# A change to a kernel

A Trainium2 kernel in raw Bass. Each change is traced through the code before it is run; then its result is given, and at the end why.

## The inputs

From the reference program:

~~~python
D_MODEL = 1024
BATCH = 1
SEQ = 256
DEPTH = 2
N_MIXERS = 4
PLE_DIM = 256
ALPHA = (2 * DEPTH) ** 0.25
BETA_INIT = (8 * DEPTH) ** -0.25
LN_EPS = 1e-5
GM_CHUNK = 128
GM_WIDTH = 2 * D_MODEL
GM_GROUPS = 8
FOX_HEADS = 16
FOX_HEAD_DIM = D_MODEL // FOX_HEADS
FOX_BLOCK = 128
GDN_HEADS = 8
GDN_DK = 128
GDN_DV = 128
GDN_CONV = 4
GDN_CHUNK = 64
SSD_INNER = 2 * D_MODEL
SSD_HEAD_DIM = 64
SSD_HEADS = SSD_INNER // SSD_HEAD_DIM
SSD_GROUPS = 4
SSD_STATE = 128
SSD_CONV = 4
SSD_CHUNK = 64
D_FF = 3584
N_EXPERTS = 8
TOP_K = 2
N_LAYERS_PER_MIXER = tuple((DEPTH - m + N_MIXERS - 1) // N_MIXERS for m in range(N_MIXERS))
N_DENSE = (DEPTH + 1) // 2
N_MOE = DEPTH // 2
kernel_name = "hybrid_interleaved_gmlp_fox_gdn_ssd_moe"
~~~

The reference program's inputs, by name, type and shape:

~~~text
x: float32 [1, 256, 1024]
p: float32 [2, 1, 256, 256]
ln_g: float32 [2, 2, 1024]
ln_b: float32 [2, 2, 1024]
gm_w_in: float32 [1, 1024, 4096]
gm_b_in: float32 [1, 4096]
gm_ln_g: float32 [1, 2048]
gm_ln_b: float32 [1, 2048]
gm_w_s: float32 [1, 8, 128, 128]
gm_b_s: float32 [1, 8, 128]
gm_w_out: float32 [1, 2048, 1024]
fox_w_in: float32 [1, 1024, 3088]
fox_b_f: float32 [1, 16]
fox_w_out: float32 [1, 1024, 1024]
gdn_w_in: float32 [0, 1024, 4112]
gdn_conv_w: float32 [0, 4, 3072]
gdn_a_log: float32 [0, 8]
gdn_dt_bias: float32 [0, 8]
gdn_norm_g: float32 [0, 128]
gdn_w_out: float32 [0, 1024, 1024]
ssd_w_in: float32 [0, 1024, 5152]
ssd_conv_w: float32 [0, 4, 3072]
ssd_conv_b: float32 [0, 3072]
ssd_dt_bias: float32 [0, 32]
ssd_a_log: float32 [0, 32]
ssd_d: float32 [0, 32]
ssd_norm_g: float32 [0, 2048]
ssd_w_out: float32 [0, 2048, 1024]
ffn_w_gate: float32 [1, 1024, 3584]
ffn_w_up: float32 [1, 1024, 3584]
ffn_w_down: float32 [1, 3584, 1024]
moe_w_router: float32 [1, 1024, 8]
moe_w_gate: float32 [1, 8, 1024, 3584]
moe_w_up: float32 [1, 8, 1024, 3584]
moe_w_down: float32 [1, 8, 3584, 1024]
ple_w_gate: float32 [2, 1024, 1024]
ple_b_gate: float32 [2, 1024]
ple_w_proj: float32 [2, 256, 1024]
~~~

## The kernel

This version passes the check below. Parts that the changes do not touch are left out, as marked.

~~~python
from contextlib import ExitStack
import concourse.bass as bass
from concourse import mybir
F32 = mybir.dt.float32
F32R = mybir.dt.float32r
BF16 = mybir.dt.bfloat16
I32 = mybir.dt.int32
ALU = mybir.AluOpType
ACT = mybir.ActivationFunctionType
AX = mybir.AxisListType.X
P = 128
W = 512
RAW = 6
SPL = 3
RING = 16
PANEL = 1792
CAP = 96
# ... lines 18 to 21 left out
def build_trunk(nc, x, p, ln_g, ln_b, gm_w_in, gm_b_in, gm_ln_g, gm_ln_b, gm_w_s, gm_b_s, gm_w_out,
                fox_w_in, fox_b_f, fox_w_out, ffn_w_gate, ffn_w_up, ffn_w_down,
                moe_w_router, moe_w_gate, moe_w_up, moe_w_down, ple_w_gate, ple_b_gate, ple_w_proj, out):
    _, S, D = x.shape
# ... lines 26 to 28 left out
    KD = D // P
# ... lines 30 to 36 left out
    NE = moe_w_router.shape[2]
    NJ = F // W
    ALPHA = float((2 * DEPTH) ** 0.25)
    assert T == 2 and D == 2 * W and F % W == 0 and GW == 4 * W and GC * 2 == W and PD == 2 * P
    assert gm_w_s.shape[2] == P and S == 2 * P
# ... lines 42 to 51 left out
    G_PROJ = G_FOUT + D // (2 * P)
    G_MOE = G_PROJ + 1
    NPAN = F // PANEL
    QTR = PANEL // 4
    CH = PANEL // P
    SLOT = PANEL
    X_BLK = 24
    N_RING = NE * NPAN * X_BLK
    CYC = N_RING // RING
    ROUNDS = -(-S // CAP)
    NQ = CAP * 4
    assert N_RING % RING == 0 and F % PANEL == 0 and QTR == CH * G3 and RING * SLOT == (RAW + 2 * SPL + 2) * 4 * W
    assert ROUNDS * CAP >= S and CAP == 3 * G3
    BIG = NE - FEW
    assert CUT == 2 * G3
# ... lines 67 to 83 left out
    assert len(ORDER) == NE * NPAN and FINISHED[-1] == NE - 1
# ... lines 85 to 91 left out
    NGX = 2 + 2 * KD
# ... lines 93 to 110 left out
    def at(name, shape, dt, offset=None):
# ... lines 112 to 114 left out
        if offset is None:
# ... lines 116 to 122 left out
    ring, _ = at("ring", [P, RING, SLOT], F32, ring_at)
    raw_at = cursor[0]
    raw = keep("raw", [P, RAW, 4, W])
    split = keep("split", [P, SPL, 2, 4, W], F32R)
    split1, _ = at("split1", [P, SPL + 1, 2, 4, W], F32R, raw_at + (RAW - 2) * 4 * 4 * W)
# ... lines 128 to 140 left out
    assert nxt <= end_a
# ... lines 142 to 148 left out
    assert nxt <= end_a
    y_out, _ = at("y_out", [P, 2, 3 * 2 * P], F32, par_b_at)
    table = nc.dram_tensor("expert_rows", (TABLE + 1, D), F32)
# ... lines 152 to 195 left out
    assert iota_nxt[0] <= iota_at + 4 * P
# ... lines 197 to 212 left out
    assert w_nxt <= wf_at + 3 * 4 * KD * H
# ... lines 214 to 224 left out
    row_i = keep("row_i", [P, 2, T], I32)
    ph = (cursor[0] + LINE - 1) // LINE * LINE
    u, nxt = at("u", [P, T, GW], F32, ph)
    v, nxt = at("v", [P, T, GW], F32, nxt)
    ws_raw, _ = at("ws_raw", [P, GG, P], F32, ph)
    ws_t, end = at("ws_t", [P, GG, P], F32, nxt)
    acc, nxt = at("acc", [P, T, D], F32, ph)
    xh, _ = at("xh", [P, T, D], F32R, ph)
    bth, nxt = at("bth", [P, 4, S], F32R, nxt)
    btl, nxt = at("btl", [P, 4, S], F32R, nxt)
    ptl1, _ = at("ptl1", [P, PD // P, S], F32R, nxt + 4 * W)
    sg, nxt = at("sg", [P, T, W], F32, nxt)
    hb, nxt = at("hb", [P, T, W], F32, nxt)
    per_layer = nxt
    spare, _ = at("spare", [P, 2, 4, W], F32R, ph + 4 * T * D)
    assert ph + 4 * T * D + 4 * 8 * W == per_layer
    end = max(end, nxt)
    xt, nxt = at("xt", [P, 2, KD, NQ], F32, ph + 4 * T * D)
    rows_in, _ = at("rows_in", [P, 3, D], F32, ph + 4 * T * D)
    m_bt_last, y_nxt = at("m_bt_last", [P, 3, CH, G3], F32, ph + 4 * T * D + 4 * KD * NQ)
    y_last, y_nxt = at("y_last", [P, D], F32, y_nxt)
    assert y_nxt <= nxt
    m_sg, m_nxt = at("m_sg", [P, 3, QTR], F32, nxt)
    end = max(end, m_nxt)
    pn0, nxt = at("pn0", [P, T, PD], F32, per_layer)
    pth, nxt = at("pth", [P, PD // P, S], F32R, nxt)
    ptl, nxt = at("ptl", [P, PD // P, S], F32R, nxt)
    turned_hb, _ = at("turned_hb", [P, 4, S], F32, nxt)
    bth2, half_pp = at("bth2", [P, 4, S], F32R, nxt)
    btl2, _ = at("btl2", [P, 4, S], F32R, half_pp)
    pp0, nxt = at("pp0", [P, T, D], F32, nxt)
    end = max(end, nxt)
    sig = acc
    q_nat, nxt = at("q_nat", [P, T, H, FA], F32, ph)
    k_nat, nxt = at("k_nat", [P, T, H, FA], F32, nxt)
    v_nat, nxt = at("v_nat", [P, T, D], F32, nxt)
    qk_t, nxt = at("qk_t", [P, 2, 2 * S], F32, nxt)
    prob, nxt = at("prob", [P, 3, 3 * P], F32, nxt)
    prob_t, nxt = at("prob_t", [P, 2, 3 * P], F32, nxt)
    nmax = at("nmax", [P, 2, T], F32, nxt)[0]
    rsum = at("rsum", [P, 3, T], F32, nxt + 32)[0]
    rinv = at("rinv", [P, 3, T], F32, nxt + 64)[0]
    end = max(end, nxt + 96)
    assert end <= nc.sbuf_usable_end, (end, nc.sbuf_usable_end)
    ps = [nc.alloc_psum_tensor(f"ps{i}", [P, W], F32) for i in range(8)]
# ... lines 270 to 276 stand in the diff
                    gb=sem(f"gate_biased{i}"), gs=sem(f"gate_sigmoid{i}"))
               for i in range(2)]
    x_landed = [sem(f"x_landed{i}") for i in range(2 * T)]
    chunk_landed = [sem(f"chunk_landed{i}") for i in range(6)]
    chunk_hi = sem("chunk_hi")
    chunk_lo = sem("chunk_lo")
    ws_landed = sem("ws_landed")
    b_in_landed = [sem(f"b_in_landed{i}") for i in range(3)]
    bank_full = sem("bank_full")
    sum_read = sem("sum_read")
    gln_landed = sem("gln_landed")
    bs_landed = sem("bs_landed")
    ln0_landed = sem("ln0_landed")
    ln1_landed = sem("ln1_landed")
    pleb_landed = sem("pleb_landed")
    pn_landed = [sem("pn0_landed"), sem("pn1_landed")]
    wf_landed = sem("wf_landed")
    bf_landed = sem("bf_landed")
    wr_landed = sem("wr_landed")
    out_landed = sem("out_landed")
    const_step = sem("const_step")
    const_ready = sem("const_ready")
    ws_tp = sem("ws_tp")
    ws_copied = sem("ws_copied")
    ws_masked = sem("ws_masked")
    gm_biased = sem("gm_biased")
    gm_gelu = sem("gm_gelu")
    v_normed = sem("v_normed")
    sv_full = sem("sv_full")
    mixed = sem("mixed")
    acc_init = sem("acc_init")
    silu_done = sem("silu_done")
    hid_ready = sem("hid_ready")
    hb_turned = sem("hb_turned")
    hb_hi = sem("hb_hi")
    hb_lo = sem("hb_lo")
    down_hi = sem("down_hi")
    down_lo = sem("down_lo")
    spare_hi = sem("spare_hi")
    part_full = sem("part_full")
    part_added = sem("part_added")
    small_split = sem("small_split")
    small_full = sem("small_full")
    small_copied = sem("small_copied")
    f_full = sem("f_full")
    f_exp = sem("f_exp")
    f_abs = sem("f_abs")
    f_log = sem("f_log")
    f_logf = sem("f_logf")
    c_full = sem("c_full")
    qk_ready = sem("qk_ready")
    fin_copied = sem("fin_copied")
    at_qk = sem("at_qk")
    at_qkc = sem("at_qkc")
    at_log = sem("at_log")
    at_max = sem("at_max")
    at_exp = sem("at_exp")
    at_pt = sem("at_pt")
    at_ptc = sem("at_ptc")
    at_o = sem("at_o")
    at_norm = sem("at_norm")
    at_ohi = sem("at_ohi")
    at_olo = sem("at_olo")
    lg_full = sem("lg_full")
    gap_ready = sem("gap_ready")
    gap_exp = sem("gap_exp")
    mem_ready = sem("mem_ready")
    rank_full = sem("rank_full")
    placed = sem("placed")
    route_ready = sem("route_ready")
    xh_ready = sem("xh_ready")
    xl_ready = sem("xl_ready")
    sel_ready = sem("sel_ready")
    st_full = sem("st_full")
    st_copied = sem("st_copied")
    every_ready = sem("every_ready")
    gx_full = sem("gx_full")
# ... lines 354 to 359 stand in the diff
    zero_made = sem("zero_made")
    zero_stored = sem("zero_stored")
    rows_ready = sem("rows_ready")
    rows_landed = [sem(f"rows_landed{i}") for i in range(3)]
    rows_added = sem("rows_added")
    last_low = sem("last_low")
    last_high = sem("last_high")
    e_silu = sem("e_silu")
    e_hid = sem("e_hid")
    last_full = sem("last_full")
    last_gate = sem("last_gate")
    proj_copied = sem("proj_copied")
    dve_step = sem("dve_step")
    dve_step2 = sem("dve_step2")
    def cols(w, n0, half):
        return w[half * 4 * P:(half + 1) * 4 * P, bass.ds(n0, W)].rearrange("(c p) n -> p c n", p=P)
    def rows(w, k0):
        return w[bass.ds(k0, 2 * P), :].rearrange("(c p) n -> p c n", p=P)
    def flat(t):
        return t.rearrange("p (c t) n -> p c (t n)", c=2)
    def o_chunk(p, which):
        if p < KD // 2:
            return (oth, otl)[which][:, p, :]
        return (hth, htl)[which][:, p, :]
    H_NORM3 = 6 * T
    NB = NE * NPAN
    def gu_at(b):
        return X_BLK * b - 8 if b else 0
    def down_at(b):
        return X_BLK * b + 32 if b < NB - 1 else N_RING - 8
    def rows_used(c):
        return ((c + 1) * D - 1) // SLOT + 1
    def rows_freed(c):
        return (c + 1) * D // SLOT if c < CH - 1 else 8
    def last_slot(end):
        return (end - ring_at - 1) // (4 * SLOT)
    def used_last(end):
        return G_MOE + N_RING - RING + last_slot(end) + 1
    USED_MOE = G_MOE + N_RING
    USED_ALL = G_MOE + ROUNDS * N_RING
    RAW_END = [ring_at + (i + 1) * 4 * 4 * W for i in range(RAW)]
    SPLIT_END = [RAW_END[-1] + (i + 1) * 2 * 4 * 4 * W for i in range(SPL)]
    SPLIT1_END = [RAW_END[-1]] + SPLIT_END
    whole = ExitStack()
    block = whole.enter_context(nc.Block())
    @block.sync
    def _(sp):
        g = [0]
        def load(src, by_rows=False):
            n = g[0]
            g[0] += 1
            slot = n % RAW
            if n >= RAW:
                sp.wait_ge(streams[0]["lo"], n - RAW + 1)
            dst = flat(raw[:, slot]) if by_rows else raw[:, slot]
            sp.dma_start(dst, src).then_inc(raw_landed[slot], 16)
        for i, nb in enumerate(GIN_ORDER):
            for half in range(2):
                if i == 0:
                    for m in range(T):
                        part = slice(half * W, (half + 1) * W)
                        sp.dma_start(h[:, m, part], x[0, m * P:(m + 1) * P, part])\
                            .then_inc(x_landed[half * T + m], 16)
                if i == 0:
                    g[0] += 1
                    for c in range(4):
                        k = 4 * half + c
                        sp.dma_start(raw[:, half, c, :], gm_w_in[0, k * P:(k + 1) * P, nb * W:(nb + 1) * W])\
                            .then_inc(raw_landed[half] if c == 3 else chunk_landed[3 * half + c], 16)
                else:
                    load(cols(gm_w_in[0], nb * W, half))
        for k in range(GW // (2 * P)):
            load(rows(gm_w_out[0], k * 2 * P), True)
        def block_loads(first, g0, gate, up, j, skip=0):
            for n in range(skip, 4):
                wait_load(g0 + n, first + n, cols((gate, up)[n // 2], j * W, n % 2))
        def wait_load(gv, gs, src, by_rows=False):
            slot = gs % RAW
            sp.wait_ge(streams[0]["lo"], gv - RAW + 1)
            dst = flat(raw[:, slot]) if by_rows else raw[:, slot]
            sp.dma_start(dst, src).then_inc(raw_landed[slot], 16)
        def swiglu_loads(first, g0, gate, up, down, headed=False):
            block_loads(first, g0, gate, up, 0, 2 if headed else 0)
            with sp.Fori(1, NJ) as j:
                gj = sp.snap(g0 + 4 + (j - 1) * G_BLK)
                block_loads(first + 4, gj, gate, up, j)
                for k in range(2):
                    wait_load(gj + 4 + k, first + 8 + k, rows(down, (j - 1) * W + k * 2 * P), True)
            for k in range(2):
                n = G_BLK * NJ - 2 + k
                wait_load(g0 + n, first + n, rows(down, (NJ - 1) * W + k * 2 * P), True)
        swiglu_loads(G_FFN, G_FFN, ffn_w_gate[0], ffn_w_up[0], ffn_w_down[0])
        g[0] = G_PLE
        load(rows(ple_w_proj[0], 0), True)
        for nb in range(2):
            for half in range(2):
                load(cols(ple_w_gate[0], nb * W, half))
        for nb in range(N_FIN):
            for half in range(2):
                load(cols(fox_w_in[0], FIN_COLS[nb] * W, half))
        for k in range(D // (2 * P)):
            load(rows(fox_w_out[0], k * 2 * P), True)
        load(rows(ple_w_proj[1], 0), True)
        expert_of = {}
        def find_experts():
            for e in range(1, NE):
                expert_of[e] = sp.value_load(expert_i[0:1, e:e + 1], min_val=0, max_val=NE - 1)
        def expert_cols(w, e, j, k):
            part = w[0, 0:1] if e == 0 else w[0, bass.ds(expert_of[e], 1)]
            return part[:, k * P:(k + 1) * P, j * PANEL:(j + 1) * PANEL].rearrange("e p n -> p e n")
# ... lines 470 to 476 stand in the diff
                e, j = ORDER[b]
                for k in range(2 * KD):
# ... lines 479 to 487 stand in the diff
                    if start < RAW_END[g % RAW] and end > RAW_END[g % RAW] - 4 * 4 * W]
            if held:
                sp.wait_ge(streams[0]["lo"], max(held) + 1)
            held = [g for g in range(G_MOE - SPL, G_MOE)
                    if start < SPLIT_END[g % SPL] and end > SPLIT_END[g % SPL] - 2 * 4 * 4 * W]
            if held:
                sp.wait_ge(streams[0]["used"], max(held) + 1)
            if end > SPLIT_END[-1]:
                sp.wait_ge(lg_full, T)
# ... lines 497 to 504 stand in the diff
                find_experts()
        sp.wait_ge(route_ready, 1)
        with sp.If(sp.value_load(cnt_i[0:1, 0:1], min_val=0, max_val=S + CAP - CUT) > CAP):
# ... lines 508 to 520 stand in the diff
                for i in range(pieces):
                    sp.wait_ge(streams[1]["h"], 2 * T + 1 + 2 * m + nb + i)
                    part = slice(nb * W + i * (W // pieces), nb * W + (i + 1) * (W // pieces))
                    sp.dma_start(out[0, m * P:(m + 1) * P, part], h[:, m, part]).then_inc(out_landed, 16)
        sp.wait_ge(out_landed, 16 * (2 * T + 1))
    @block.gpsimd
    def _(pool):
        step = [0]
        def seq(ins):
            step[0] += 1
            ins.then_inc(const_step, 1)
            pool.wait_ge(const_step, step[0])
        def bcast(dst, src, s):
            pool.dma_start(dst, src.partition_broadcast(P)).then_inc(s, 16)
        seq(pool.memset(ident[:, :], 0.0))
        seq(pool.affine_select(out=ident[:, :], in_=ident[:, :], compare_op=ALU.not_equal, fill=1.0, base=0,
                               pattern=[[-1, P]], channel_multiplier=1))
        seq(pool.memset(ones[:, :], 1.0))
        seq(pool.affine_select(out=upper[:, :], in_=ones[:, :], compare_op=ALU.is_ge, fill=0.0, base=0,
                               pattern=[[1, P]], channel_multiplier=-1))
        seq(pool.memset(mask_f[:, :], 0.0))
        seq(pool.affine_select(out=mask_f[:, :], in_=mask_f[:, :], compare_op=ALU.is_ge, fill=-1e30, base=0,
                               pattern=[[-1, P]], channel_multiplier=1))
        seq(pool.tensor_copy(mask[:, :], mask_f[:, :]))
        seq(pool.tensor_copy(upper_b[:, :], upper[:, :]))
        seq(pool.tensor_copy(ones_b[:, :], ones[:, :]))
        seq(pool.tensor_copy(ident_b[:, :], ident[:, :]))
        seq(pool.iota(iota_i[:, :], pattern=[[1, P]], base=1, channel_multiplier=0))
        seq(pool.tensor_copy(iota[:, :], iota_i[:, :]))
        seq(pool.iota(prio_i[:, :], pattern=[[-1, NE]], base=NE, channel_multiplier=0))
        seq(pool.tensor_copy(prio[:, :], prio_i[:, :]))
        seq(pool.tensor_copy(tie[:, :], prio_i[:, :]))
        seq(pool.tensor_scalar(number[:, :], prio[:, :], -1.0, float(NE), ALU.mult, ALU.add))
        seq(pool.memset(tie[:, 0:1], float(16 * S)))
        seq(pool.memset(short_by[:, 0:BIG], 0.0))
        pool.memset(short_by[:, BIG:NE], float(CAP - CUT)).then_inc(const_ready, 1)
        pool.wait_ge(streams[0]["hi"], 1)
        bcast(b_in[:, GW:GW + W], gm_b_in[0, GW:GW + W], b_in_landed[0])
        pool.wait_ge(streams[0]["hi"], 2)
        pool.dma_start(ws_raw[:, :, :], gm_w_s[0].rearrange("g t s -> t g s")).then_inc(ws_landed, 16)
        pool.wait_ge(streams[0]["hi"], 3)
        bcast(b_in[:, GW + W:2 * GW], gm_b_in[0, GW + W:2 * GW], b_in_landed[1])
        pool.wait_ge(streams[0]["hi"], 5)
        bcast(b_in[:, 0:GW], gm_b_in[0, 0:GW], b_in_landed[2])
        for i, src in enumerate((gm_ln_g, gm_ln_b)):
            bcast(par_b[:, 2 * i:2 * i + 2, :].rearrange("p a d -> p (a d)"), src[0], gln_landed)
# ... lines 567 to 578 left out
                bcast(dst[:, 2 * n, :], ln_g[layer, n], s)
                bcast(dst[:, 2 * n + 1, :], ln_b[layer, n], s)
        pool.wait_ge(gm_biased, 2 * N_GIN)
        norms(ln0, 0, ln0_landed)
        pool.wait_ge(mixed, 2 * T * 2)
        norms(par_b, 1, ln1_landed)
        def gate_rest(n):
            pool.wait_ge(streams[1]["hi"], n + 1)
            pool.tensor_tensor(split1[:, n, 1], raw[:, n], split1[:, n, 0].bitcast(F32), ALU.subtract)\
                .then_inc(streams[1]["lo"], 1)
        pool.wait_ge(streams[0]["used"], G_FFN)
        pool.dma_start(pn0[:, :, :], p[0, 0].rearrange("(m p) n -> p m n", p=P)).then_inc(pn_landed[0], 16)
        pool.wait_ge(streams[0]["h"], 4 * T)
        pool.dma_start(pn1[:, :, :], p[1, 0].rearrange("(m p) n -> p m n", p=P)).then_inc(pn_landed[1], 16)
        pool.wait_ge(rows_ready, 1)
        pool.memset(zeros[0:4, :], 0.0).then_inc(zero_made, 1)
        pool.wait_ge(zero_made, 1)
        pool.dma_start(table[0:1, :].rearrange("o (a n) -> (o a) n", a=4), zeros[0:4, :])\
            .then_inc(zero_stored, 16)
        def gather_rows(first, rows):
            for i in range(2 * T):
                if i == 3:
                    pool.wait_ge(rows_added, first + 1)
                pool.indirect_dma_start(rows_in[:, i % 3, :], None, table[0:rows, :],
                                        bass.IndirectOffsetOnAxis(ap=row_i[:, i // T, i % T:i % T + 1], axis=0))\
                    .then_inc(rows_landed[i % 3], 16)
        pool.wait_ge(zero_stored, 16)
        for b in range(2):
            pool.wait_ge(y_stored[b], 32 * (4 - b))
        gather_rows(0, 1 + ROWS - CUT)
        pool.wait_ge(route_ready, 1)
        with pool.If(pool.value_load(cnt_i[0:1, 0:1], min_val=0, max_val=S + CAP - CUT) > CAP):
            pool.wait_ge(rows_ready, 2)
            for b in range(2):
                pool.wait_ge(y_stored[b], 32 * (4 * ROUNDS - b))
            gather_rows(2 * T, 1 + TABLE - CUT)
        for n in range(4):
            gate_rest(n)
    @block.scalar
    def _(act):
        s0 = streams[0]
        def round_hi(g, times=1):
            slot, ss = g % RAW, g % SPL
            act.wait_ge(raw_landed[slot], 16 * (g // RAW + 1))
            if g >= SPL:
# ... lines 624 to 630 stand in the diff
            act.wait_ge(raw_landed[gs % RAW], rv * 16)
            act.wait_ge(s0["used"], gv - SPL + 1)
            nc.scalar.copy(split[:, gs % SPL, 0], raw[:, gs % RAW]).then_inc(s0["hi"], 1)
        nt = [0, 0]
        def tp_hi(dst, n=W, which=0):
            st = streams[which]
            act.wait_ge(st["tp"], nt[which] + 1)
            bank = ps[6 + nt[which] % 2]
            nc.scalar.copy(dst, bank[:, 0:n].rearrange("p (c t) -> p c t", t=P)).then_inc(st["tp_hi"], 1)
            nt[which] += 1
        def stream_t(dst, q, m):
            return dst[:, 4 * q:4 * q + 4, m * P:(m + 1) * P]
        def ln_sqrt(k, which=0, m=slice(None)):
            act.wait_ge(streams[which]["var"], k)
            nc.scalar.activation(std[:, m], var[:, m], ACT.Sqrt).then_inc(streams[which]["std"], 1)
        def stream_hi(which=0):
            for q in range(2):
                for m in range(T):
                    tp_hi(stream_t(hth, q, m), W, which)
        def norm_sqrt(k, m, which=0):
            ln_sqrt((0 if which else 1 + (k - 1) * T) + m + 1, which, slice(m, m + 1))
        def tile_hi(m, which=0):
            for q in range(2):
                tp_hi(stream_t(hth, q, m), W, which)
        def chunk_hi_of(half, c):
            act.wait_ge(raw_landed[half] if c == 3 else chunk_landed[3 * half + c], 16)
            nc.scalar.copy(split[:, half, 0, c, :], raw[:, half, c, :]).then_inc(s0["hi"] if c == 3 else chunk_hi, 1)
        for m in range(T):
            tp_hi(stream_t(hth, 0, m))
        for c in range(2):
            chunk_hi_of(0, c)
        for m in range(T):
            tp_hi(stream_t(hth, 1, m))
        for c in range(2, 4):
            chunk_hi_of(0, c)
        for c in range(4):
            chunk_hi_of(1, c)
        for i in range(N_GIN):
            round_hi(2 * i + 2)
            round_hi(2 * i + 3)
            act.wait_ge(gm_biased, T * (i + 1))
            nb = GIN_ORDER[i] * W
            dst = u[:, :, nb:nb + W] if nb < GW else v[:, :, nb - GW:nb - GW + W]
            nc.scalar.activation(dst, dst, ACT.Gelu_apprx_tanh).then_inc(gm_gelu, 1)
            if i == 4:
                ln_sqrt(1)
        for q in range(5):
# ... lines 678 to 680 left out
            if q >= 1:
                round_hi(G_GOUT + 2 * q, times=2 if q == 4 else 1)
                if q == 3:
                    act.wait_ge(raw_landed[(G_FFN + 1) % RAW], 16 * ((G_FFN + 1) // RAW + 1))
                    act.wait_ge(s0["tp_lo"], 3 * 2 * T)
                    nc.scalar.copy(spare[:, 0], raw[:, (G_FFN + 1) % RAW]).then_inc(spare_hi, 1)
# ... lines 687 to 706 left out
        def dense_block(j, gj, rj):
            def rnd(k):
                round_at(gj + k, g + 4 + k, rj + ((g + 4 + k) // RAW - (g + 4) // RAW))
# ... lines 710 to 720 left out
        with act.Fori(1, NJ - 1) as j:
            gj = act.snap(g + 4 + (j - 1) * G_BLK)
            rj = act.snap((g + 4) // RAW + j)
            dense_block(j, gj, rj)
            round_at(gj + 6, g + 10, rj + ((g + 10) // RAW - (g + 4) // RAW))
        g_last = g + 4 + (NJ - 2) * G_BLK
        assert g_last % SPL == (g + 4) % SPL and g_last % RAW == (g + 4) % RAW
        dense_block(NJ - 1, g_last, (g + 4) // RAW + NJ - 1)
# ... lines 729 to 732 left out
        act.wait_ge(raw_landed[(g + G_DENSE - 1) % RAW], 16 * ((g + G_DENSE - 1) // RAW + 1))
        act.wait_ge(s0["used"], g + G_DENSE - SPL)
        for i in range(2):
            nc.scalar.copy(split[:, (g + G_DENSE - 1) % SPL, 0, 2 * i:2 * i + 2, :],
                           raw[:, (g + G_DENSE - 1) % RAW, 2 * i:2 * i + 2, :]).then_inc(s0["hi"] if i else down_hi, 1)
# ... lines 738 to 742 left out
        def ple(g0, ready, last):
            st = streams[0]
# ... lines 745 to 755 left out
        def last_ple():
            st = streams[1]
# ... lines 758 to 868 left out
        def store(e, ready, reuse, copied, row):
            b = FINISHED.index(e) % 2
            act.wait_ge(s0["used"], ready)
            if reuse is not None:
# ... lines 873 to 886 left out
        def experts(r, blocks=range(NB)):
            used0, full0, store0, copy0, row0, hid0, gx0 = [0 if r is None else act.snap(r * n)
                                                            for n in (N_RING, 1, 32 * NE // 2, 2 * NE, ROWS, NB, NGX)]
            for b in blocks:
                e, j = ORDER[b]
                act.wait_ge(s0["used"], used0 + (G_MOE + gu_at(b) + KD))
                if b or r is not None:
                    act.wait_ge(bt_ready, hid0 + b)
# ... lines 895 to 898 left out
                if b == 0:
                    rest_gathered(gx0)
                if b == 0 and r is None:
# ... lines 902 to 904 left out
                if b and ORDER[b - 1][1] == NPAN - 1:
                    done = ORDER[b - 1][0]
                    n = FINISHED.index(done)
                    store(done, used0 + (G_MOE + down_at(b - 1) + 8),
                          None if r is None and n < 2 else store0 + 32 * (n // 2),
                          copy0 + 2 * (n + 1), row0 + (1 + first_row(done)))
# ... lines 911 to 918 left out
        experts(None, range(NB - 1))
        with act.If(most > CAP):
            experts(None, [NB - 1])
            act.wait_ge(rows_added, 2 * T)
            with act.Fori(1, ROUNDS) as r:
                store(NE - 1, act.snap(G_MOE + r * N_RING), act.snap(r * (32 * NE // 2) - 32), act.snap(r * (2 * NE)),
                      act.snap(r * ROWS - (CUT - 1)))
                for b in range(2):
                    act.wait_ge(y_stored[b], act.snap(r * (32 * NE // 2)))
# ... lines 928 to 935 left out
        with act.If(most <= CAP):
            experts(None, [NB - 1])
# ... lines 938 to 949 left out
    def _(dve):
        s0 = streams[0]
        step = [0, 0]
        def seq(ins, which=0):
# ... lines 954 to 957 left out
        def rest_lo(g, times=1):
            slot, ss = g % RAW, g % SPL
            dve.wait_ge(s0["hi"], g + 1)
            nc.vector.tensor_tensor(split[:, ss, 1], raw[:, slot], split[:, ss, 0].bitcast(F32), ALU.subtract)\
                .then_inc(s0["lo"], times)
        def rest_at(gv, gs):
            dve.wait_ge(s0["hi"], gv + 1)
            nc.vector.tensor_tensor(split[:, gs % SPL, 1], raw[:, gs % RAW], split[:, gs % SPL, 0].bitcast(F32),
                                    ALU.subtract).then_inc(s0["lo"], 1)
        nt = [0, 0]
        def tp_lo(dst, hi, n=W, which=0):
            st = streams[which]
# ... lines 970 to 976 left out
        def stream_lo(q, m, which=0):
            tp_lo(stream_t(htl, q, m), stream_t(hth, q, m), W, which)
        def ln_var(n_stats, which=0):
            for m in range(T):
                seq(nc.vector.bn_aggr(mv[:, m, :], stats[:, m, 0:n_stats, :].rearrange("p a b -> p (a b)")), which)
            nc.vector.tensor_scalar(var[:, :], mv[:, :, 1], LN_EPS, None, ALU.add)\
                .then_inc(streams[which]["var"], 1)
        def ln_rstd(k, which=0, m=slice(None)):
            dve.wait_ge(streams[which]["std"], k)
# ... lines 986 to 990 left out
        def centre(t, m, part, gain, which=0):
# ... lines 992 to 996 left out
        def acc_stats(m, half, which=0):
            seq(nc.vector.bn_stats(stats[:, m, half, :], acc[:, m, half * W:(half + 1) * W]), which)
        def norm(k, total, par, n, which=0, meanwhile=None):
            for m in range(T):
# ... lines 1001 to 1011 left out
                if m == T - 1 and meanwhile is not None:
                    meanwhile(0)
                seq(nc.vector.bn_aggr(mv[:, m, :], stats[:, m, 0:2, :].rearrange("p a b -> p (a b)")), which)
                nc.vector.tensor_scalar(var[:, m:m + 1], mv[:, m, 1:2], LN_EPS, None, ALU.add)\
                    .then_inc(streams[which]["var"], 1)
                if m == T - 1 and meanwhile is not None:
                    meanwhile(1)
                for half in range(2):
# ... lines 1020 to 1023 left out
                    scale_bias(h, acc, m, part, par[:, 2 * n + 1, part]).then_inc(streams[which]["h"], 1)
# ... lines 1025 to 1117 left out
        nc.vector.tensor_tensor(spare[:, 1], raw[:, (G_FFN + 1) % RAW], spare[:, 0].bitcast(F32), ALU.subtract)
# ... lines 1119 to 1178 left out
        with dve.Fori(1, NJ - 1) as j:
            gj = dve.snap(g + 4 + (j - 1) * G_BLK)
# ... lines 1181 to 1183 left out
        assert g_last % SPL == (g + 4) % SPL and g_last % RAW == (g + 4) % RAW
# ... lines 1185 to 1191 left out
        for i in range(2):
            dve.wait_ge(s0["hi"] if i else down_hi, g + G_DENSE if i else 1)
            nc.vector.tensor_tensor(split[:, ss, 1, 2 * i:2 * i + 2, :],
                                    raw[:, (g + G_DENSE - 1) % RAW, 2 * i:2 * i + 2, :],
# ... lines 1196 to 1198 left out
        def ple(g0, pp, last):
            st = streams[0]
# ... lines 1201 to 1217 left out
        def last_ple():
            st = streams[1]
# ... lines 1220 to 1322 left out
        def select_first(slot):
            for m in range(T):
                ins = nc.vector.tensor_scalar(every[:, m, 0, :], iota[:, 0:CAP], slot(m), None, ALU.is_equal)
            ins.then_inc(every_ready, 1)
        def select_rest(at_e):
            for half, first in ((0, 1), (1, 4)):
                n = 4 * half + 4 - first
                for m in range(T):
                    ramp = iota[:, 0:CAP].rearrange("p (a s) -> p a s", a=1).broadcast_to([P, n, CAP])
                    slot = slots[:, m, at_e(first, n)].rearrange("p (e a) -> p e a", a=1).broadcast_to([P, n, CAP])
                    ins = nc.vector.tensor_tensor(every[:, m, first:first + n, :], ramp, slot, ALU.is_equal)
                ins.then_inc(every_ready, 1)
        def rest_x(first, m):
            dve.wait_ge(xh_ready, first + (m + 1))
# ... lines 1337 to 1436 left out
        def experts(r, blocks=range(NB)):
            used0, silu0, hid0, full0, gx0 = [0 if r is None else dve.snap(r * n) for n in (N_RING, 3 * NB, NB, 1, NGX)]
            def hidden(b):
                dve.wait_ge(s0["used"], used0 + (G_MOE + gu_at(b) + 2 * KD))
# ... lines 1441 to 1447 left out
            def turn(b, s, groups, t, q):
                tokens, feats = slice(t * G3, (t + 1) * G3), slice(s * G3, (s + 1) * G3)
                part = m_sg[tokens, q:q + 1, :].rearrange("p q (n c) -> p (q c) n", c=CH)
                return nc.vector.transpose((m_bt_last if b == NB - 1 else m_bt)[feats, groups, :, :], part)
            def turn_hidden(b):
                dve.wait_ge(e_hid, hid0 + (b + 1))
                if 0 < b < NB - 1:
                    dve.wait_ge(s0["used"], used0 + (G_MOE + down_at(b - 1) + 8))
# ... lines 1456 to 1462 left out
            for b in blocks:
                e, j = ORDER[b]
                hidden(b)
                if b == 0:
                    rest_gathered(gx0)
                    dve.wait_ge(gx_full, gx0 + NGX)
                turn_hidden(b)
                if (e, j) == (NE - 1, SEL_J):
                    if r is not None:
                        dve.wait_ge(st_full, full0)
                    select(slice(e, e + 1) if r is None else bass.ds(dve.snap(r * NE + e), 1))
                if r is None:
# ... lines 1475 to 1483 left out
        experts(None, range(NB - 1))
        with dve.If(most > CAP):
            experts(None, [NB - 1])
            with dve.Fori(1, ROUNDS) as r:
                for m in range(T):
                    rest_x(dve.snap(r * T), m)
                select_first(lambda m: slots[:, m, bass.ds(dve.snap(r * NE), 1)])
                select_rest(lambda e, n: bass.ds(dve.snap(r * NE + e), n))
# ... lines 1492 to 1508 left out
        with dve.If(most <= CAP):
            experts(None, [NB - 1])
# ... lines 1511 to 1519 left out
    def _(pe):
        s0 = streams[0]
        def mm(o, a, b, start, stop):
            return nc.tensor.matmul(o, a, b, start=start, stop=stop)
        def mm3(o, ah, al, slot, c, start, stop):
            w = spare if slot is None else split[:, slot]
# ... lines 1526 to 1529 left out
        def turn(srcs, which=0):
            st = streams[which]
# ... lines 1532 to 1538 left out
        def turned(which=0):
            pe.wait_ge(streams[which]["tp_lo"], nt[which])
        def quarter(t, m, q):
            return [t[:, m, (4 * q + c) * P:(4 * q + c + 1) * P] for c in range(4)]
        def cols_granules(g, banks, st=s0, g_of=None, fresh=None, between=None):
            for half in range(2):
                if fresh is not None:
                    pe.wait_ge(st["tp_lo"], fresh + T * (half + 1))
                pe.wait_ge(st["lo"], g + half + 1)
                for c in range(4):
                    k = 4 * half + c
                    for m in range(T):
                        tok = slice(m * P, (m + 1) * P)
                        last = mm3(ps[banks[m]][:, :], hth[:, k, tok], htl[:, k, tok],
                                   ((g if g_of is None else g_of) + half) % SPL, c, k == 0, k == KD - 1)
                last.then_inc(st["used"], 1)
                if half == 0 and between is not None:
                    between()
        def cols_by_tile(g, banks, fresh, between=None):
            for m in range(T):
                tok = slice(m * P, (m + 1) * P)
                for half in range(2):
# ... lines 1561 to 1570 left out
                    if m == 0 and half == 1 and between is not None:
                        between()
        def rows_granule(g, ah, al, k0, first, final, banks=(0, 1, 2, 3)):
            pe.wait_ge(s0["lo"], g + 1)
            for kk in range(2):
                for m in range(T):
                    tok = slice(m * P, (m + 1) * P)
                    for half in range(2):
                        last = mm3(ps[banks[2 * m + half]][:, :], ah[:, k0 + kk, tok], al[:, k0 + kk, tok], g % SPL,
                                   2 * kk + half, first and kk == 0, final and kk == 1)
# ... lines 1581 to 1672 left out
        def turn_half(q, which=0):
            for m in range(T):
                n_h[0] += 1
                pe.wait_ge(streams[which]["h"], n_h[0])
                turn(quarter(h, m, q), which)
        def turn_tile(m, which=0, between=None):
            for q in range(2):
                n_h[0] += 1
                if q and between is not None:
                    between()
                pe.wait_ge(streams[which]["h"], n_h[0])
# ... lines 1684 to 1687 left out
        def down(gv, gs, n0, between=None):
            pe.wait_ge(s0["lo"], gv + 2)
            for i in range(2 * T):
                m, half = i // 2, i % 2
                if i == 2 and between is not None:
# ... lines 1693 to 1720 left out
        with pe.Fori(1, NJ - 1) as j:
            dense_block(j, pe.snap(g + 4 + (j - 1) * G_BLK))
# ... lines 1723 to 1743 left out
        def last_ple(between):
            st = streams[1]
# ... lines 1746 to 1768 left out
        def small(bank, n, wsh, wsl, fresh, tiles=range(T)):
            for m in tiles:
                tok = slice(m * P, (m + 1) * P)
                o = ps[bank][0:n, tok]
                for k in range(KD):
                    if fresh is not None and k % 4 == 0:
# ... lines 1775 to 1886 left out
        for i in range(N_FIN):
            if i == 2 or i == 3:
                pe.wait_ge(fin_copied, T * (i - 1))
            elif i > 3:
# ... lines 1891 to 1893 left out
            elif i < 3:
# ... lines 1895 to 1920 left out
        pe.wait_ge(at_olo, KD)
        rows_last(G_FOUT + 2, hth, htl, 4)
        fresh = nt[0]
        turn_tile(0)
        pe.wait_ge(sum_read, 2 * T + 2)
        rows_granule(G_PROJ, pth1, ptl1, 0, True, True, banks=(4, 5, 0, 1))
        pe.wait_ge(sum_read, 4 * T)
        small(2, NE, wrh, wrl, fresh, (0,))
        turn_tile(1)
        small_turn(3, NE, 2, (0,)).then_inc(lg_full, 1)
        pe.wait_ge(proj_copied, 3 * T)
        small(4, NE, wrh, wrl, fresh, (1,))
        small_turn(5, NE, 3, (1,)).then_inc(lg_full, 1)
        keep_busy(7, 26)
        pe.wait_ge(mem_ready, T)
        prefix(2, NE, member_b, upper_b, ones_b)
        mm(ps[2][:, T * NE:(T + 1) * NE], ones_b[:, :], member_b[:, 0, :], True, False)
        mm(ps[2][:, T * NE:(T + 1) * NE], ones_b[:, :], member_b[:, 1, :], False, True).then_inc(rank_full, 1)
        def gather_expert_0(x_at, at_e):
            pe.wait_ge(xh_ready, x_at)
            pe.wait_ge(xl_ready, x_at)
            pe.wait_ge(every_ready, at_e)
            for k in range(KD):
                o = ps[FIRST_BANKS[k // 4]][:, k % 4 * CAP:(k % 4 + 1) * CAP]
                for x in (xh, xl):
                    for m in range(T):
                        last = mm(o, x[:, m, k * P:(k + 1) * P], every[:, m, 0, :], x is xh and m == 0,
                                  x is xl and m == T - 1)
                if k % 4 == 3:
                    last.then_inc(gx_full, 1)
        def gather_rest(at_e, gx0):
            for n in range(2 * KD):
                half, k = n // KD, n % KD
                if k == 0:
                    pe.wait_ge(every_ready, at_e + (half + 1))
                if n >= 3:
                    pe.wait_ge((gx_act, gx_dve)[(n - 3) % 2], gx0 + (2 + (n - 3) // 2))
                e0 = 4 * half if half else 1
                o = ps[REST_BANKS[n % 3]][:, 0:(4 * half + 4 - e0) * CAP]
                for x in (xh, xl):
                    for m in range(T):
                        one = every[:, m, e0:4 * half + 4, :].rearrange("p e s -> p (e s)")
                        last = mm(o, x[:, m, k * P:(k + 1) * P], one, x is xh and m == 0, x is xl and m == T - 1)
                last.then_inc(gx_full, 1)
        def scatter_last(bank, m, half):
# ... lines 1966 to 1982 stand in the diff
                            for t in range(4):
                                if narrow(b):
                                    grp, quarter = t % 2, t // 2 * 2 + q
                                else:
                                    grp, quarter = (t, q) if t < 3 else (q, 3)
                                tok = e % 4 * CAP + grp * G3
                                last = mm(ps[bank][t * G3:(t + 1) * G3, 0:QTR], xt[:, e // 4, k, tok:tok + G3],
                                          ring[:, slot, quarter * QTR:(quarter + 1) * QTR], k == 0, k == KD - 1)
                        last.then_inc(s0["used"], 1)
            def down(b):
                pe.wait_ge(bt_ready, hid0 + (b + 1))
                j = ORDER[b][1]
                bt = m_bt_last if b == NB - 1 else m_bt
# ... lines 1996 to 2003 stand in the diff
                        for t in range(4):
                            last = mm(ps[5][t * G3:(t + 1) * G3, :], bt[:, t % 2, c, :],
                                      row[:, t // 2 * W:(t // 2 + 1) * W], j == 0 and c == 0,
                                      j == NPAN - 1 and c == CH - 1)
                    else:
                        for t, q, n in PIECES:
                            grp, n0 = (t, q) if t < 3 else (q, 3)
                            last = mm(ps[2 + q // 2][t * G3:(t + 1) * G3, q % 2 * 2 * P:(q % 2 + n) * 2 * P],
                                      bt[:, grp, c, :], row[:, n0 * 2 * P:(n0 + n) * 2 * P],
                                      j == 0 and c == 0 and q != 1, j == NPAN - 1 and c == CH - 1 and (n == 2 or q != 0))
                    freed = rows_freed(c) - (rows_freed(c - 1) if c else 0)
                    if freed:
                        last.then_inc(s0["used"], freed)
            def select_turn():
                pe.wait_ge(sel_ready, sel0 + 1)
                for m in range(T):
                    last = nc.tensor.transpose(ps[4][0:CAP, m * P:(m + 1) * P], sel[:, m, :], ident[:, :])
                last.then_inc(st_full, 1)
            for b in range(NB + 1):
                if b < NB:
                    if b == 0:
                        pe.wait_ge(gx_act, gx0 + 1)
                        pe.wait_ge(gx_dve, gx0 + 1)
                    else:
                        pe.wait_ge(e_hid, hid0 + b)
                    if b == 1:
                        pe.wait_ge(gx_act, gx0 + (1 + KD))
                        pe.wait_ge(gx_dve, gx0 + (1 + KD))
                    gate_up(b)
                    if b == 0:
                        pe.wait_ge(route_ready, 1)
                        gather_rest(at_e, gx0)
                    if ORDER[b] == (NE - 1, SEL_J + 1):
                        select_turn()
                if b:
                    e, j = ORDER[b - 1]
                    if j == 0 and e not in (0, BIG):
                        pe.wait_ge(y_copied, copy0 + 2 * (FINISHED.index(e - 1) + 1))
                    elif j == 0 and r is not None:
                        pe.wait_ge(y_copied, copy0)
                    down(b - 1)
        def last_stage(sel_done):
            for m in range(T):
                for half in range(2):
                    if m == 0:
# ... lines 2049 to 2063 left out
        with pe.If(most > CAP):
            with pe.Fori(1, ROUNDS) as r:
                pe.wait_ge(y_copied, pe.snap(r * (2 * NE)))
                gather_expert_0(pe.snap((r + 1) * T), pe.snap(r * 3 + 1))
# ... lines 2068 to 2070 left out
_INS = ["x", "p", "ln_g", "ln_b", "gm_w_in", "gm_b_in", "gm_ln_g", "gm_ln_b", "gm_w_s", "gm_b_s", "gm_w_out",
        "fox_w_in", "fox_b_f", "fox_w_out", "ffn_w_gate", "ffn_w_up", "ffn_w_down",
        "moe_w_router", "moe_w_gate", "moe_w_up", "moe_w_down", "ple_w_gate", "ple_b_gate", "ple_w_proj"]
# ... lines 2074 to 2089 left out
~~~

## The check

Each version is built for the chip and then run in the instruction-level simulator with its race detector on. The run must end, and the outputs must be finite and agree with the reference within bounds. A version can fail by a data race, a semaphore race, a deadlock, NaN or inf, wrong values, a read of memory that it has not written, or a refusal by the build. The simulator fills memory that was never written with NaN and refuses most reads of bytes that still belong to an earlier tile. The race detector takes semaphore waits and drains, with what follows from them, as order. Queue order serves between TensorE's matmuls and transposes, except in the row-tile case below; on another engine it does not order a compute instruction's write after an earlier compute instruction's read, whatever the distance. It also counts as data races, when nothing orders them, two engines on one PSUM bank and 32-partition quadrant, reads included; two matmuls from different row tiles of one tiling mode into one bank and quadrant; and two Pool instructions in which different Q7 cores both read or both write the same 16 partitions, the cores being counted from each operand's start partition. A wait on an engine's compute instruction covers its earlier compute instructions. Most reads of SBUF or PSUM bytes last written under another tensor's name are refused, padding included.

## Change 1, to the kernel above

~~~diff
--- before.py
+++ after.py
@@ -270,7 +270,6 @@
     def sem(name):
         return nc.alloc_semaphore(name)
     raw_landed = [sem(f"raw_landed{i}") for i in range(RAW)]
-    raw_landed2 = [sem(f"raw_landed2_{i}") for i in range(4)]
     streams = [dict(hi=sem(f"hi_split{i}"), lo=sem(f"lo_split{i}"), used=sem(f"used{i}"),
                     tp=sem(f"tp_filled{i}"), tp_hi=sem(f"tp_hi{i}"), tp_lo=sem(f"tp_lo{i}"),
                     var=sem(f"ln_var{i}"), std=sem(f"ln_std{i}"), h=sem(f"h_ready{i}"),
@@ -354,6 +353,7 @@
     gx_act = sem("gx_act")
     gx_dve = sem("gx_dve")
     ring_landed = [sem(f"ring_landed{i}") for i in range(RING)]
+    down_landed = [sem(f"down_landed{i}") for i in range(4)]
     bt_ready = sem("bt_ready")
     y_copied = sem("y_copied")
     y_stored = [sem(f"y_stored{i}") for i in range(2)]
@@ -470,7 +470,7 @@
         def expert_rows(w, e, j, i):
             part = w[0, 0:1] if e == 0 else w[0, bass.ds(expert_of[e], 1)]
             part = part[:, j * PANEL:(j + 1) * PANEL, :].rearrange("e (p c) n -> p e (c n)", p=P)
-            return part[:, :, i * SLOT:(i + 1) * SLOT]
+            return part[:, :, i * 2 * SLOT:(i + 1) * 2 * SLOT]
         def ring_load(n):
             slot, landed = n % RING, ring_landed[n % RING]
             for b in range(max(0, n // X_BLK - 2), min(NB, n // X_BLK + 2)):
@@ -479,9 +479,12 @@
                     if n == gu_at(b) + k:
                         w = (moe_w_gate, moe_w_up)[k // KD]
                         sp.dma_start(ring[:, slot:slot + 1], expert_cols(w, e, j, k % KD)).then_inc(landed, 16)
-                for i in range(8):
-                    if n == down_at(b) + i:
-                        sp.dma_start(ring[:, slot:slot + 1], expert_rows(moe_w_down, e, j, i)).then_inc(landed, 16)
+                for i in range(4):
+                    if n == down_at(b) + 2 * i:
+                        sp.dma_start(ring[:, slot:slot + 2].rearrange("p (a s) n -> p a (s n)", a=1),
+                                     expert_rows(moe_w_down, e, j, i))                            .then_inc(down_landed[i] if b < NB - 1 else landed, 16)
+        def second_half(n):
+            return any(n in range(down_at(b) + 1, down_at(b) + 8, 2) for b in range(NB))
         def ring_space(n):
             start, end = ring_at + n * 4 * SLOT, ring_at + (n + 1) * 4 * SLOT
             held = [g for g in range(G_MOE - RAW, G_MOE)
@@ -497,8 +500,8 @@
         for n in range(N_RING):
             if n < RING:
                 ring_space(n)
-            else:
-                sp.wait_ge(streams[0]["used"], G_MOE + n - RING + 1)
+            elif not second_half(n):
+                sp.wait_ge(streams[0]["used"], G_MOE + n - RING + (2 if second_half(n + 1) else 1))
             ring_load(n)
             if n == RING - 1:
                 sp.wait_ge(placed, 1)
@@ -508,13 +511,15 @@
             for r in range(1, ROUNDS):
                 find_experts()
                 for n in range(N_RING):
-                    sp.wait_ge(streams[0]["used"], G_MOE + r * N_RING + n - RING + 1)
+                    if not second_half(n):
+                        sp.wait_ge(streams[0]["used"],
+                                   G_MOE + r * N_RING + n - RING + (2 if second_half(n + 1) else 1))
                     ring_load(n)
             sp.wait_ge(streams[0]["used"], USED_ALL)
         for n in range(4):
             sp.wait_ge(streams[0]["used"], used_last(RAW_END[n]))
             sp.dma_start(raw[:, n], cols(ple_w_gate[1], n // 2 * W, n % 2))\
-                .then_inc(raw_landed2[n], 16)
+                .then_inc(raw_landed[n], 16)
         for m in range(T):
             for nb in range(2):
                 pieces = 2 if nb == 1 and m == T - 1 else 1
@@ -624,7 +629,7 @@
                 act.wait_ge(s0["used"], g - SPL + 1)
             nc.scalar.copy(split[:, ss, 0], raw[:, slot]).then_inc(s0["hi"], times)
         def gate_hi(n):
-            act.wait_ge(raw_landed2[n], 16)
+            act.wait_ge(raw_landed[n], 16 * (-(-(G_MOE - n) // RAW) + 1))
             act.wait_ge(s0["used"], used_last(SPLIT1_END[n]))
             nc.scalar.copy(split1[:, n, 0], raw[:, n]).then_inc(streams[1]["hi"], 1)
         def round_at(gv, gs, rv):
@@ -1966,17 +1971,23 @@
             return mm(ps[bank][:, :], sel_t[0:CUT, m * P:(m + 1) * P], y_last[0:CUT, half * W:(half + 1) * W],
                       True, True)
         def experts(r):
-            land0, hid0, copy0, sel0, gx0 = [0 if r is None else pe.snap(r * n)
-                                             for n in (16 * CYC, NB, 2 * NE, 1, 1 + KD)]
+            land0, land0_pair, down0, hid0, copy0, sel0, gx0 = [0 if r is None else pe.snap(r * n)
+                                             for n in (16 * NB, 16 * (NB + 1), 16 * (NB - 1), NB, 2 * NE, 1, 1 + KD)]
             silu0, at_e = [n if r is None else pe.snap(r * step + n) for step, n in ((3 * NB, 0), (3, 1))]
-            def landed(n):
-                pe.wait_ge(ring_landed[n % RING], land0 + 16 * (n // RING + 1))
+            def landed(b, n):
+                last_pair = n % RING - down_at(NB - 1) % RING in (0, 2, 4, 6)
+                pe.wait_ge(ring_landed[n % RING], (land0_pair if last_pair else land0) + 16 * (b + 1))
                 return n % RING
+            def down_has(b, i):
+                if b == NB - 1:
+                    pe.wait_ge(ring_landed[down_at(b) % RING + 2 * i], land0_pair + 16 * (NB + 1))
+                else:
+                    pe.wait_ge(down_landed[i], down0 + 16 * (b + 1))
             def gate_up(b):
                 e = ORDER[b][0]
                 for which, banks in enumerate((gate_banks(b), up_banks(b))):
                     for k in range(KD):
-                        slot = landed(gu_at(b) + which * KD + k)
+                        slot = landed(b, gu_at(b) + which * KD + k)
                         for q, bank in enumerate(banks):
                             if which == 1 and k == 0 and bank in gate_banks(b):
                                 pe.wait_ge(e_silu, silu0 + (3 * b + gate_banks(b).index(bank) + 1))
@@ -1996,8 +2007,8 @@
                 got = 0
                 first = down_at(b) % RING
                 for c in range(CH):
-                    while got < rows_used(c):
-                        assert landed(down_at(b) + got) == first + got
+                    while 2 * got < rows_used(c):
+                        down_has(b, got)
                         got += 1
                     row = ring[:, first:first + 8].rearrange("p s n -> p (s n)")[:, c * D:(c + 1) * D]
                     if narrow(b):
~~~

### Trace

1. Hunks in order.
   - `raw_landed2` (4 semaphores) goes; `down_landed` (4) comes.
   - `expert_rows` returns pieces of `2 * SLOT`.
   - `ring_load` issues 4 down DMAs per block, each over two ring slots. They signal `down_landed[i]`, or `ring_landed` for the last block.
   - `second_half(n)` is new. The SP loops skip odd halves and wait one granule further for a pair, in round 0 and in later rounds.
   - The last gate loads signal `raw_landed[n]`, and `gate_hi` waits for a computed count.
   - PE `experts` gets new bases `land0`, `land0_pair`, `down0`, a new `landed(b, n)` and `down_has`. The `got` loop in `down` counts pairs.

2. Constants: KD=8, NE=8, F=3584, PANEL=1792, NPAN=2, NB=16, X_BLK=24, N_RING=384, RING=16, CH=14, ROUNDS=3. `gu_at`: 0, 16, 40, 64, ..., 352. `down_at`: 32, 56, ..., 368 for b=14, and 376 for b=15. Down slots start at 0 for even b and at 8 for odd b (32%16=0, 56%16=8, 368%16=0, 376%16=8). Every gate/up run is 16 granules long, so it visits each slot exactly once per block.

3. Shapes. `ring[:, slot:slot + 2]` is [128, 2, 1792], which rearranges to [128, 1, 3584]. The source is [128, 1, 14336] cut at `i * 2 * SLOT`, again [128, 1, 3584]. 4·3584 = 14336 = CH·D, so nothing is missing or out of bounds. The highest start slot is 14, which ends at 16. Both sides are contiguous per partition, F32 to F32, on an SP queue. The element placed at flat offset x of the eight slots is the same as with eight loads.

4. Does `ring_load` find each pair? For n=32, n//24=1 and b ranges over 0..2, which includes 0. For n=376, n//24=15 and b ranges over 13..15, which includes 15. Odd n such as 33 matches nothing, since only `down_at(b) + 2 * i` is tested. `second_half(33)` is true through `range(33, 40, 2)`; 40 is a gate granule and is not in it.

5. Space for a pair. At n=32 SP waits for used ≥ G_MOE+18, so granules 16 and 17, the last tenants of slots 0 and 1, are consumed. At n=376 it waits for G_MOE+362, covering 360 and 361 (slots 8, 9). No pair has n<16. In round 1, n=32 waits for G_MOE+384+18, the same relation. At n=40 the wait is for used 25, and granule 24 is the previous tenant of slot 8. At n=48 it is for 33: slot 0 held granule 32, half of a pair that PE waited for. Slot 1 needs 34, also asked for at n=49. The write-after-read order holds for both parities.

6. Can the stricter wait starve PE? Pair n needs granule n-15 to be used. PE consumes in the order gate_up(b), down(b-1), which is the numeric order of the granules. Granule n-15 needs only loads up to its own, all issued earlier. For n=382 it is used 368, the end of gate_up(15). This also holds for down(14)/down(15): down(15)'s first pair needs used 362, and nothing in gate_up(15) needs down data that is issued later. The `used` totals are untouched.

7. PE's data waits in `down`. `rows_used(c)`: c=0 gives 1, c=1 and c=2 give 2, c=3 gives 3, c=13 gives 8. The loop calls `down_has(b,0)` at c=0; at c=1, 2·1<2 is false and pair 0 holds rows 0 and 1. At c=3, 2<3 calls pair 1. The later calls cover rows 4-5 and 6-7, and `got` stops at 4. Each byte's pair is awaited before its first matmul.

8. Counts of `ring_landed`. In round 0 every slot gets 16 from gate/up per block, so `16 * (b + 1)` is exact. After b=15 it is 256. Slots 8, 10, 12 and 14 get a further 16 from down(15), reaching 272 = 16·(NB+1), the value `down_has` asks for. In round 1 these slots start at 272 = `land0_pair` and the others at 256 = `land0`. `last_pair` tests n%16-8 in (0,2,4,6), which is exactly those four; for slots 0..7 the difference is negative. For b=15, index 8+2·i gives 8..14.

9. Counts of `down_landed[i]`: 15 increments per round (b=0..14), and `down0` = 240·r. The wait for b=14 is 240, and round 1 begins at 256. Exact.

10. Could two in-flight DMAs fill one semaphore? The Trainium skill's DMA page warns that two DMAs in flight sharing a semaphore can satisfy a wait early. For `down_landed[i]`, pair i of block b+1 is issued after used ≥ G_MOE+24b+42+2i. Block b's down ends at count 24b+40, and PE passed its waits before that. Blocks 14 and 15 are adjacent, but 15 signals other semaphores. For `ring_landed[8]`, granule 376 is issued after PE consumed 360 and so after its wait at 256. Round 1's granule 8 waits for used 377, which PE reaches after `down_has(15,0)`; slot 10 waits for 379, after `down_has(15,1)`. Slots 12 and 14 follow likewise. No wait can be met by a foreign increment.

11. Write after write across DMAs: each replacement follows a `used` that follows PE's wait on the old DMA. This includes odd slots, where the old load may be the second half of a pair; the pair's semaphore covers both halves.

12. `raw_landed` reuse. Is the count right? `-(-(G_MOE - n) // RAW)` is a ceiling, the number of g<G_MOE with g%6=n. Each granule must add 16 once. Granules 0 and 1 add once, at `c == 3`, the rest going to `chunk_landed`. The dense section issues 4+6·6+2 = 42 loads in cyclic slots. Earlier rounding waits `16 * (g // RAW + 1)` already rely on that same count up to G_PROJ = G_MOE-1, where g//6+1 equals the ceiling for the last g of each residue. The new load is one more. It is issued after `used_last`, beyond G_MOE, so all old waits on that slot were passed. The count closes.

13. Are other users of the removed name or of old `landed` present? Every printed use of `raw_landed2` is replaced. Left-out lines of `last_ple` cannot be checked. Both printed calls of `landed` are changed, and the tuple has 7 names and 7 values.

14. PE takes two more snapped values inside the loop. The Trainium skill does not give a register limit; no printed line shows exhaustion. The semaphore total is unchanged: minus 4, plus 4.

15. Final raw and split1 overwrites use `used_last`, whose slots 0..15 hold granules 368..383 in both versions. Each of those was awaited by PE through a pair, so order stands.

16. Weighing: no fault found. The riskiest new access is the pair DMA's write to its second, odd slot, closed by the `(2 if second_half(n + 1) else 1)` wait. The riskiest count is the mixed `ring_landed` total over rounds, closed by `land0_pair`. The forecast is a pass, with small doubt over registers and unseen lines.

Verdict before the run: it passes the check (chance of passing: 88 in 100).

### Result

The version passed the check.

## Why change 1 passed

A near version failed with a semaphore race:

~~~text
SemaphoreRace: PE (I-15050) waits for semaphore $232 down_landed0 >= 240, which can be met by SP (I-1618) (incremented it to 240) and also by SP (I-1638) (incremented it to 256): on hardware the wait may pass after either.
~~~

From that version to this one:

~~~diff
--- before.py
+++ after.py
@@ -483,5 +483,5 @@
                     if n == down_at(b) + 2 * i:
                         sp.dma_start(ring[:, slot:slot + 2].rearrange("p (a s) n -> p a (s n)", a=1),
-                                     expert_rows(moe_w_down, e, j, i)).then_inc(down_landed[i], 16)
+                                     expert_rows(moe_w_down, e, j, i))                            .then_inc(down_landed[i] if b < NB - 1 else landed, 16)
         def second_half(n):
             return any(n in range(down_at(b) + 1, down_at(b) + 8, 2) for b in range(NB))
@@ -1972,12 +1972,16 @@
                       True, True)
         def experts(r):
-            land0, down0, hid0, copy0, sel0, gx0 = [0 if r is None else pe.snap(r * n)
-                                             for n in (16 * NB, 16 * NB, NB, 2 * NE, 1, 1 + KD)]
+            land0, land0_pair, down0, hid0, copy0, sel0, gx0 = [0 if r is None else pe.snap(r * n)
+                                             for n in (16 * NB, 16 * (NB + 1), 16 * (NB - 1), NB, 2 * NE, 1, 1 + KD)]
             silu0, at_e = [n if r is None else pe.snap(r * step + n) for step, n in ((3 * NB, 0), (3, 1))]
             def landed(b, n):
-                pe.wait_ge(ring_landed[n % RING], land0 + 16 * (b + 1))
+                last_pair = n % RING - down_at(NB - 1) % RING in (0, 2, 4, 6)
+                pe.wait_ge(ring_landed[n % RING], (land0_pair if last_pair else land0) + 16 * (b + 1))
                 return n % RING
             def down_has(b, i):
-                pe.wait_ge(down_landed[i], down0 + 16 * (b + 1))
+                if b == NB - 1:
+                    pe.wait_ge(ring_landed[down_at(b) % RING + 2 * i], land0_pair + 16 * (NB + 1))
+                else:
+                    pe.wait_ge(down_landed[i], down0 + 16 * (b + 1))
             def gate_up(b):
                 e = ORDER[b][0]
~~~

Between two neighbouring blocks, `down_landed[i]` is safe because the later pair waits for `used` ≥ G_MOE+24b+42+2i. PE passes that count only after `down(b)`, which ends at 24b+40. The last step breaks the pattern: `down_at(14)` = 368 and `down_at(15)` = 376 are 8 apart. Granule 376 waits only for `used` ≥ G_MOE+362, inside `gate_up(15)` (352 to 367) and before PE reaches `down(14)`. Both pairs can be in flight together.

The near version let both add to `down_landed[i]`. Its message shows this: PE waits for `down_landed0 >= 240`, which SP can meet with the increment to 240 (likely block 14) or to 256 (likely block 15).

Here `down_landed[i] if b < NB - 1 else landed` sends the last pair to `ring_landed[8 + 2 * i]`. Its last gate/up increment there, to 256, was awaited by PE before `used` 361 + 2i, and the pair's load waits for 362 + 2i. `land0_pair` counts the 17 increments per round, and `down0` the 15.

The rule comes from the message (one wait, two possible increments). The Trainium skill's DMA page gives the chip's side: two DMAs in flight on one semaphore can pass a wait early, so use one semaphore per in-flight slot.

The trace in hindsight. The forecast was right. Step 10 decided it: it asked whether two DMAs in flight could fill one semaphore, and noted that "Blocks 14 and 15 are adjacent, but 15 signals other semaphores". Steps 8 and 9 recount correctly: 272 on slots 8, 10, 12 and 14, 256 on the other slots, and 240 on `down_landed[i]`. Step 13 left the unprinted lines of `last_ple` open, and step 14 left the register limit open. The pass settles that the build accepts the two extra snapped values and meets no undefined name.

To carry over. When several DMA loads are merged and given a semaphore of their own, check the irregular last block: whether its load can be issued with neither the consumer's wait on the previous load with the same semaphore nor that load's own increment ordered before it, and whether the per-round counts follow any rerouted increment.
